# A change to a kernel

A Trainium2 kernel in Tile for eight cores. Each change is traced through the code before it is run; then its result is given, and at the end why.

## The inputs

From the reference program:

~~~python
D_MODEL = 1024
BATCH = 1
SEQ = 1024
DEPTH = 1
GRID_W = 64
CTX_LEN = 256
MLSTM_HEADS = 4
MLSTM_DH = 128
MLSTM_W = MLSTM_HEADS * MLSTM_DH
MLSTM_CHUNK = 64
QK_CONV = 3
N_GATES = 4 * MLSTM_HEADS
ATTN_HEADS = 8
KV_HEADS = 2
ATTN_DH = 64
ATTN_W = ATTN_HEADS * ATTN_DH
KV_W = KV_HEADS * ATTN_DH
GQA_GROUP = ATTN_HEADS // KV_HEADS
WINDOW = 128
ATTN_BLOCK = 128
ROPE_BASE = 10000.0
ROPE_AXIS_PAIRS = ATTN_DH // 4
MIX_W = MLSTM_W + ATTN_W
IN_SPLITS = (2 * MLSTM_W, 3 * MLSTM_W, 4 * MLSTM_W, 4 * MLSTM_W + N_GATES,
             4 * MLSTM_W + N_GATES + ATTN_W, 4 * MLSTM_W + N_GATES + ATTN_W + KV_W)
IN_COLS = 4 * MLSTM_W + N_GATES + ATTN_W + 2 * KV_W
D_FF = 2816
FFN_CONV = 3
EPS = 1e-6
kernel_name = 'hymba_mlstm_swa_convglu_dit'
_drawn_inputs = setup_float32
def setup_float32(seed: int = 0) -> dict:
    key = jax.random.key(0)
    ks = jax.random.split(key, 20)
    nrm = lambda k, shape, s: jax.random.normal(k, shape, jnp.float32) * s
    f_bias = jnp.linspace(3.0, 6.0, MLSTM_HEADS, dtype=jnp.float32)
    zero_h = jnp.zeros((MLSTM_HEADS,), jnp.float32)
    gate_base = jnp.stack([zero_h, f_bias, zero_h, f_bias]).reshape(-1)
    return {
        'x': nrm(ks[0], (BATCH, SEQ, D_MODEL), 1.0),
        'c': nrm(ks[1], (BATCH, D_MODEL), 1.0),
        'ctx': nrm(ks[2], (BATCH, CTX_LEN, D_MODEL), 1.0),
        'c_ctx': nrm(ks[3], (D_MODEL,), 1.0),
        'w_ada': nrm(ks[4], (DEPTH, D_MODEL, 6 * D_MODEL), 0.5 * D_MODEL ** -0.5),
        'b_ada': nrm(ks[5], (DEPTH, 6 * D_MODEL), 0.02),
        'norm_mix': 1.0 + nrm(ks[6], (DEPTH, D_MODEL), 0.02),
        'norm_ffn': 1.0 + nrm(ks[7], (DEPTH, D_MODEL), 0.02),
        'w_in': nrm(ks[8], (DEPTH, D_MODEL, IN_COLS), D_MODEL ** -0.5),
        'gate_b': gate_base[None, :] + nrm(ks[9], (DEPTH, N_GATES), 0.1),
        'qk_conv_w': nrm(ks[10], (DEPTH, QK_CONV, 2 * MLSTM_W), QK_CONV ** -0.5),
        'qk_conv_b': nrm(ks[11], (DEPTH, 2 * MLSTM_W), 0.02),
        'mlstm_norm': 1.0 + nrm(ks[12], (DEPTH, MLSTM_W), 0.02),
        'attn_sink': nrm(ks[13], (DEPTH, ATTN_HEADS), 0.5),
        'w_out': nrm(ks[14], (DEPTH, MIX_W, D_MODEL), MIX_W ** -0.5),
        'w_up': nrm(ks[15], (DEPTH, D_MODEL, 2 * D_FF), D_MODEL ** -0.5),
        'ffn_conv_w': nrm(ks[16], (DEPTH, FFN_CONV, D_FF), FFN_CONV ** -0.5),
        'ffn_conv_b': nrm(ks[17], (DEPTH, D_FF), 0.02),
        'w_down': nrm(ks[18], (DEPTH, D_FF, D_MODEL), D_FF ** -0.5),
        'final_norm': 1.0 + nrm(ks[19], (D_MODEL,), 0.02),
    }
def setup_float32(seed=0):
    import zlib
    import numpy as np
    out = dict(_drawn_inputs(seed))
    spreads = {}
    factors = {'ctx': 3.172,
     'norm_mix': 8.0,
     'norm_ffn': 8.0,
     'qk_conv_b': 173.944,
     'mlstm_norm': 32.398,
     'attn_sink': 8.0,
     'ffn_conv_b': 23.414,
     'final_norm': 22.655}
    for name, (base, spread) in spreads.items():
        noise = np.random.default_rng([zlib.crc32(name.encode()), seed]).standard_normal(out[name].shape)
        drawn = base * np.exp(spread * noise) if base else spread * noise
        out[name] = jnp.asarray(drawn.astype(out[name].dtype))
    for name, factor in factors.items():
        out[name] = (out[name] * factor).astype(out[name].dtype)
    return out
def setup_inputs():
    return {k: jnp.asarray(v).astype(jnp.bfloat16) for k, v in setup_float32(0).items()}
~~~

## The kernel

This version passes the check below. Parts that the changes do not touch are left out, as marked.

~~~python
import math
import numpy as np
from concourse import bass, mybir
from concourse.libnrt import PhysicalAddress, get_dma_mask_from_physical, logical_to_physical_core_id
FP = mybir.dt.float32
BF = mybir.dt.bfloat16
HF = mybir.dt.float16
AF = mybir.ActivationFunctionType
ALU = mybir.AluOpType
AX = mybir.AxisListType
GROUPS = [list(range(8))]
D = 1024
# ... lines 13 to 15 left out
NEG = -30000.0
LNC = math.log(0.25 * 128 ** -0.5)
# ... lines 18 to 20 left out
def _consts():
# ... lines 22 to 31 left out
    causal = np.where(a[:, None] <= a[None, :], 0.0, NEG)
    mprev = np.where(a[None, :] >= a[:, None], 0.0, NEG)
    mnext = np.where(a[None, :] <= a[:, None], 0.0, NEG)
    i2 = np.zeros((128, 128))
    for n in range(10):
        i2[n, n] = -1.0
        i2[32 + n, n] = -1.0
    cb = np.concatenate([i, jj, r, causal, mprev, mnext, i2, np.ones((128, 128))], 1).astype(bf)
# ... lines 40 to 49 left out
    rope = np.stack([cs, csf]).astype(np.float16)
    sp_ = np.zeros((2, 128, 128))
    for m in list(range(8)) + [14, 15]:
# ... lines 53 to 58 left out
    return cb, cf, rope, perm
def kernel(tc, ins, outs):
    nc = tc.nc
    v, s, g, pe, sp = nc.vector, nc.scalar, nc.gpsimd, nc.tensor, nc.sync
# ... lines 63 to 67 left out
    x, ctx, w_in = ins["x"], ins["ctx"], ins["w_in"]
    pid = sp.partition_id()
    dr = pid // 4
    hd = pid % 4
    gpid = g.partition_id()
    gdr = gpid // 4
    ghd = gpid % 4
# ... lines 75 to 86 stand in the diff
            return PS.tile([128, 512], BF, name="mmb", tag="mm")
        def big():
            return PS2.tile([128, 1024], FP, name="big")
        WU = 45056
        WID = [768, 640, 768, 640]
        BOF = [0]
        for b in range(8):
            BOF.append(BOF[-1] + 16 * WID[b // 2])
        wada = [ar.tile([128, 4, 768], BF, name=f"wada{i}", offset=i * 6144) for i in range(2)]
        xraw = [ar.tile([128, D], BF, name=f"xraw{i}", offset=12288 + 2048 * i) for i in range(2)]
        xhat = [ar.tile([128, D], HF, name=f"xhat{i}", offset=20480 + 2048 * i) for i in range(2)]
        hTc = ar.tile([128, 8, 256], HF, name="hTc", offset=24576)
        w_q = ar.tile([128, 8, 128], BF, name="w_q", offset=28672)
        w_k = ar.tile([128, 8, 128], BF, name="w_k", offset=30720)
        w_a = ar.tile([128, 8, 128], BF, name="w_a", offset=32768)
        w_t = ar.tile([128, 8, 194], BF, name="w_t", offset=34816)
        uq = ar.tile([128, 1026], HF, name="uq", offset=37920)
        uk = ar.tile([128, 1026], HF, name="uk", offset=40000)
        ukc = ar.tile([128, 258], HF, name="ukc", offset=42080)
        q_aug = ar.tile([64, 1024], HF, name="q_aug", offset=WU + BOF[5])
        k_aug = ar.tile([64, 1280], HF, name="k_aug", offset=WU + BOF[5] + 2048)
        ua = ar.tile([128, 1280], HF, name="ua", offset=WU + BOF[5] + 4608)
        qc = ar.tile([128, 1024], HF, name="qc", offset=WU + BOF[5] + 7168)
        hX = [ar.tile([128, 8, 4, 128], HF, name=f"hX{i}", offset=WU + BOF[6] + 8192 * i) for i in range(2)]
        cc2 = P.tile([128, 2, 8], BF, name="cc2")
        wav = ins["w_ada"][0].rearrange("(p j) c -> p j c", p=128)
        x_own = P.tile([128, D], BF, name="x_own")
        cb = P.tile([128, 1024], BF, name="cb")
        cf = P.tile([128, 384], FP, name="cf")
        permt = P.tile([128, 512], HF, name="permt")
        sv = P.tile([128, 128], BF, name="sv")
        sv2 = P.tile([128, 128], BF, name="sv2")
        rowv = P.tile([128, 4], BF, name="rowv")
        warm = P.tile([128, 1], FP, name="warm")
# ... lines 121 to 128 left out
        sp.dma_start(out=wada[0][:], in_=wav[:, 0:4, :])
        sp.dma_start(out=wada[1][:], in_=wav[:, 4:8, :])
        s.dma_start(out=cc2[:, 0], in_=ins["c"][0].rearrange("(p j) -> p j", p=128))
        s.dma_start(out=cc2[:, 1], in_=ins["c_ctx"][:].rearrange("(p j) -> p j", p=128))
        rows(s, sv, 0, ins["norm_mix"][0], 8)
        rows(s, sv, 108, ins["b_ada"][0], 6)
        sp.dma_start(out=x_own[:], in_=x[0, bass.ds(pid * 128, 128), :])
        sp.dma_start(out=cb[:], in_=cb_d[:, :])
        sp.dma_start(out=permt[:], in_=perm_d[bass.ds(dr, 1), :, :].rearrange("o p f -> (o p) f"))
        for n in range(2):
            sp.dma_start(out=xraw[n][:], in_=ctx[0, bass.ds((dr * (1 - 2 * n) + n) * 128, 128), :])
        sp.dma_start(out=w_t[:, :, 0:128], in_=wi[:, :, bass.ds(hd * 128 + 1024, 128)])
        sp.dma_start(out=w_t[:, :, 128:192], in_=wi[:, :, bass.ds(dr * 64 + 2704, 64)])
        sp.dma_start(out=w_t[:, :, 192:193], in_=wi[:, :, bass.ds(dr * 8 + hd + 2048, 1)])
        sp.dma_start(out=w_t[:, :, 193:194], in_=wi[:, :, bass.ds(dr * 8 + hd + 2052, 1)])
        sp.dma_start(out=w_k[:], in_=wi[:, :, bass.ds(hd * 128 + 512, 128)])
        sp.dma_start(out=cf[:], in_=cf_d[:, :])
        qkw = ins["qk_conv_w"][0].rearrange("t (a q) -> (t a) q", a=2)
        g.dma_start(out=sv2[8:14, :], in_=qkw[:, bass.ds(ghd * 128, 128)])
        g.dma_start(out=sv2[14:16, :], in_=ins["qk_conv_b"][0].rearrange("(a q) -> a q", a=2)[:, bass.ds(ghd * 128, 128)])
        gbv = ins["gate_b"][0].rearrange("(g h) -> g h", h=4)
        g.dma_start(out=rowv[0:1, 0:1], in_=ins["gate_b"][0:1, bass.ds(gdr * 8 + ghd, 1)])
        g.dma_start(out=rowv[0:1, 1:2], in_=ins["gate_b"][0:1, bass.ds(gdr * 8 + ghd + 4, 1)])
        g.dma_start(out=rowv[0:1, 2:3], in_=ins["attn_sink"][0:1, bass.ds(gpid, 1)])
        svf = P.tile([128, 128], BF, name="svf")
        v.memset(svf[:], 0.0)
        rows(g, svf, 8, ins["norm_ffn"][0], 8)
        rows(g, svf, 16, ins["ffn_conv_w"][0].rearrange("a b -> (a b)"), 66)
        rows(g, svf, 82, ins["ffn_conv_b"][0], 22)
        rows(g, svf, 104, ins["mlstm_norm"][0], 4)
        rows(g, sv2, 0, ins["final_norm"][:], 8)
        ident, jperm, rot, causal, mprev, mnext, i2, ones_b = (cb[:, 128 * i:128 * i + 128] for i in range(8))
        ident_f, tri_f, ones_f = (cf[:, 128 * i:128 * i + 128] for i in range(3))
        perm, svperm, identh, jh = (permt[:, 128 * i:128 * i + 128] for i in range(4))
        th = P.tile([128, 2, 8], FP, name="th")
        sc2 = P.tile([128, 2, 8], HF, name="sc2")
# ... lines 165 to 176 stand in the diff
        nmix, badaT = svT[:, 0:8], svT[:, 108:114]
        ada_s = P.tile([128, 12], FP, name="ada_s")
        v.tensor_tensor(ada_s[:].rearrange("p (i t) -> p i t", t=2), adap[:, 0:12].rearrange("p (i t) -> p i t", t=2),
                        badaT.unsqueeze(2).to_broadcast([128, 6, 2]), ALU.add)
        ada = P.tile([128, 8, 12], FP, name="ada")
# ... lines 182 to 187 left out
        mod = P.tile([128, 6, 8], FP, name="mod")
        v.scalar_tensor_tensor(mod[:, 0], adak(1, 0), 1.0, nmix, ALU.add, ALU.mult)
        v.tensor_copy(mod[:, 2], adak(0, 0))
        v.scalar_tensor_tensor(mod[:, 1], adak(1, 1), 1.0, nmix, ALU.add, ALU.mult)
        v.tensor_copy(mod[:, 3], adak(0, 1))
        nhalf = P.tile([128, 2], FP, name="nhalf")
        g.memset(nhalf[:], -0.5)
        mid = contextlib.ExitStack()
        M = mid.enter_context(tc.sbuf_pool(name="mid", bufs=1))
        junk = [ar.tile([128, D], BF, name=f"junk{i}", offset=WU + BOF[4] + 8192 + 2048 * i) for i in range(2)]
        stat = P.tile([128, 12], FP, name="stat")
        rst = P.tile([128, 12], FP, name="rst")
        def xnorm(src, dst, col, act):
            if act:
                s.activation(out=junk[0][:], in_=src[:], func=AF.Square, accum_out=stat[:, col:col + 1])
            else:
                v.scalar_tensor_tensor(junk[1][:], src[:], 1.0, src[:], ALU.mult, ALU.mult, accum_out=stat[:, col:col + 1])
            v.tensor_scalar(rst[:, col:col + 1], stat[:, col:col + 1], 1.0 / D, EPS, ALU.mult, ALU.add)
            g.tensor_tensor(rst[:, col:col + 1], rst[:, col:col + 1], nhalf[:, 0:1], ALU.pow)
            v.tensor_scalar(dst[:], src[:], rst[:, col:col + 1], None, ALU.mult)
        def modulate(out, in_, j, t, eng):
            if eng:
                v.tensor_scalar(out, in_, mod[:, t, j:j + 1], mod[:, 2 + t, j:j + 1], ALU.mult, ALU.add)
            else:
                s.activation(out=out, in_=in_, func=AF.Identity, scale=mod[:, t, j:j + 1], bias=mod[:, 2 + t, j:j + 1])
        xh_own = ar.tile([128, D], HF, name="xh_own", offset=16384)
        xnorm(x_own, xh_own, 10, True)
        xT = P.tile([128, 8, 128], BF, name="xT")
        ho = P.tile([128, 2, 8, 128], HF, name="ho")
        pps = [PS2.tile([128, 2, 512], HF, name="hop", tag="big") for _ in range(2)]
        for hf in range(2):
            for i in range(4):
                j = hf * 4 + i
                for o in range(2):
                    pe.transpose(pps[hf][:, o, 128 * i:128 * i + 128], xh_own[:, 128 * j:128 * j + 128], (identh, jh)[o])
        for hf in range(2):
# ... lines 224 to 227 left out
        with tc.collective(replica_groups=GROUPS, shared_outs=[hX[0][:], hX[1][:]], sems=2) as cc:
            for arm in tc.SwitchCoreId([mybir.EngineType.Pool], n=256):
                me = arm.logical % 8
                base = arm.logical - me
                for q in range(2):
                    tr = []
                    for d in range(8):
# ... lines 235 to 239 left out
                        tr.append(bass.RemoteDMATransfer(
                            dma_engine_mask=3 << e, srcs=[ho[:, o, 4 * q:4 * q + 4].rearrange("p a b -> p (a b)")],
                            dsts=[bass.Dst(hX[q][:, slot].rearrange("p a b -> p (a b)"), rid=pa.rid, pnc=pa.pnc,
                                           write_sem=cc.sems[q].sem)],
                            alu_op=bass.HOSTGEN_ALU_COPY))
# ... lines 245 to 247 left out
        for t, c0 in ((w_a, 0), (w_q, 0)):
            v.tensor_copy(t[:, 0, 0:1], ho[:, 0, 7, 0:1])
        sp.dma_start(out=w_a[:, :, 0:64], in_=wi[:, :, bass.ds(pid * 64 + 2064, 64)])
        sp.dma_start(out=w_a[:, :, 64:128], in_=wi[:, :, bass.ds(dr * 64 + 2576, 64)])
        sp.dma_start(out=w_q[:], in_=wi[:, :, bass.ds(hd * 128, 128)])
        rope = ar.tile([128, 2, 1024], HF, name="rope", offset=WU + BOF[3])
        sp.dma_start(out=rope[:].rearrange("p a b -> p (a b)"), in_=rope_d[bass.ds(dr, 1), :, :].rearrange("o p f -> (o p) f"))
        w_o = ar.tile([128, 8, 512], BF, name="w_o", offset=WU + BOF[4])
        sp.dma_start(out=w_o[:], in_=wi[:, :, 1536:2048])
        for n in range(2):
            xnorm(xraw[n], xhat[n], n, n == 0)
        for j2 in range(4):
            pp = mmh()
            for jj in range(2):
                for n in range(2):
                    pe.transpose(pp[:, 256 * jj + 128 * n:256 * jj + 128 * n + 128], xhat[n][:, 256 * j2 + 128 * jj:256 * j2 + 128 * jj + 128], perm)
            for jj in range(2):
                modulate(hTc[:, 2 * j2 + jj], pp[:, 256 * jj:256 * jj + 256], 2 * j2 + jj, 1, jj)
        def hsl(j, n):
# ... lines 267 to 281 stand in the diff
        nffn, fcw, fcb, mln = svF[:, 8:16], svF[:, 16:82], svF[:, 82:104], svF[:, 104:108]
        v1 = M.tile([128, 10, 129], HF, name="v1")
        va = M.tile([128, 10, 64], HF, name="va")
        gts = M.tile([128, 2, 10], FP, name="gts")
        g.memset(v1[:, :, 128:129], 1.0)
# ... lines 287 to 299 stand in the diff
            for i in range(2):
                n = 2 * n2 + i
                for j in range(8):
                    pe.matmul(pp[:, 194 * i:194 * i + 194], lhsT=hsl(j, n), rhs=w_t[:, j], start=(j == 0), stop=(j == 7))
            pv = pp[:, 0:388].rearrange("p (n c) -> p n c", n=2)
            s.copy(v1[:, 2 * n2:2 * n2 + 2, 0:128], pv[:, :, 0:128])
# ... lines 306 to 312 stand in the diff
            for i in range(4):
                j = hf * 4 + i
                pe.transpose(pp[:, 128 * i:128 * i + 128], x_own[:, 128 * j:128 * j + 128], ident)
            v.tensor_copy(xT[:, 4 * hf:4 * hf + 4].rearrange("p a b -> p (a b)"), pp[:])
        v.scalar_tensor_tensor(mod[:, 4], adak(4, 0), 1.0, nffn, ALU.add, ALU.mult)
        v.tensor_copy(mod[:, 5], adak(3, 0))
        gaf = P.tile([128, 2, 8], FP, name="gaf")
        v.tensor_copy(gaf[:, 0], adak(2, 0))
# ... lines 321 to 419 stand in the diff
        hb = P.tile([128, 2], FP, name="hb")
        v.tensor_scalar(hb[:], sv2T[:, 14:16], 0.5, None, ALU.mult)
        kc = M.tile([128, 1280], HF, name="kc")
        def conv(u, off, w, which, out):
            pp = mm()
            for i in range(3):
                pe.matmul(pp[:, 0:w], lhsT=dg[:, which * 3 + i], rhs=u[:, off + i:off + i + w], start=(i == 0), stop=(i == 2))
            tt = M.tile([128, 512], BF, name="ctmp", bufs=2)
# ... lines 428 to 482 stand in the diff
            for n in range(n0, min(9, n0 + 4)):
                pe.transpose(kp[:, 128 * (n - n0):128 * (n - n0) + 128], kc[:, 128 * n:128 * n + 128], identh)
            for n in range(n0, min(9, n0 + 4)):
                s.activation(out=kw[:, n], in_=kp[:, 128 * (n - n0):128 * (n - n0) + 128], func=AF.Identity, scale=wb[:, n:n + 1])
        qt = M.tile([128, 1024], HF, name="qt")
        sd = M.tile([128, 8, 128], BF, name="sd")
        for hf in range(2):
            v.tensor_tensor(qt[:, 512 * hf:512 * hf + 512], qc[:, 512 * hf:512 * hf + 512], ebc[:, 512 * hf:512 * hf + 512], ALU.mult)
            pp = mm()
# ... lines 492 to 495 left out
            v.tensor_tensor(sd[:, 4 * hf:4 * hf + 4].rearrange("p n t -> p (n t)"), pp[:],
                            dT[:, 4 * hf:4 * hf + 4].rearrange("p n t -> p (n t)"), ALU.mult)
        C = None
        for n in range(10):
            if n >= 2:
                m = n - 2
                hp = mm()
                pe.matmul(hp[:, 0:129], lhsT=sd[:, m], rhs=v1[:, n], start=True, stop=False)
                pe.matmul(hp[:, 0:129], lhsT=qt[:, 128 * m:128 * m + 128], rhs=Cb[:], start=False, stop=True)
                den = M.tile([128, 2], FP, name="den", bufs=2)
                v.tensor_scalar(den[:, 0:1], hp[:, 128:129], -1.0, emt[:, n:n + 1], ALU.mult, ALU.max)
                v.tensor_tensor(den[:, 0:1], den[:, 0:1], hp[:, 128:129], ALU.max)
                v.reciprocal(den[:, 1:2], den[:, 0:1])
                s.activation(out=ysend[:, m, 0:128], in_=hp[:, 0:128], func=AF.Identity, scale=den[:, 1:2])
            if n < 9:
                up = mm()
                pe.matmul(up[:, 0:129], lhsT=kw[:, n], rhs=v1[:, n], start=True, stop=True)
                Cn = M.tile([128, 129], FP, name="C", bufs=2)
                if n == 0:
                    v.tensor_copy(Cn[:], up[:, 0:129])
                else:
                    v.scalar_tensor_tensor(Cn[:], C[:], aa[:, n:n + 1], up[:, 0:129], ALU.mult, ALU.add)
                C = Cn
# ... lines 519 to 524 stand in the diff
            for j in range(8):
                pe.matmul(op[:, 128 * i:128 * i + 128], lhsT=w_o[:, j, 128 * i:128 * i + 128], rhs=ho[:, 0, j], start=(j == 0), stop=(j == 7))
        mlh = P.tile([128, 4], FP, name="mlh")
        v.tensor_scalar(mlh[:], mln, 0.5, None, ALU.mult)
        s.activation(out=og[:].rearrange("p a b -> p (a b)"), in_=op[:], func=AF.Tanh, scale=0.5)
# ... lines 530 to 551 stand in the diff
                me = arm.logical % 8
                base = arm.logical - me
                tr = []
                for d in range(8):
                    ph = logical_to_physical_core_id(base + d, arm.node_id_4)
# ... lines 557 to 560 left out
                    tr.append(bass.RemoteDMATransfer(
                        dma_engine_mask=3 << e, srcs=[ysend[:, src]],
                        dsts=[bass.Dst(r[:, me], rid=pa.rid, pnc=pa.pnc, write_sem=cc.sems[0].sem)],
                        alu_op=bass.HOSTGEN_ALU_COPY))
# ... lines 565 to 567 left out
        Fp_ = es.enter_context(tc.sbuf_pool(name="ffn", bufs=1, reuse_waits="tile"))
        y = Fp_.tile([128, 8, 128], BF, name="y", tag="Y")
        hp = mm()
        for h in range(4):
# ... lines 572 to 578 stand in the diff
                      start=True, stop=True)
        v.tensor_copy(y[:, 4:8].rearrange("p a b -> p (a b)"), ap_[:])
        sqh = Fp_.tile([128, 512], BF, name="sqh")
        s.activation(out=sqh[:], in_=hp[:], func=AF.Square)
        ssp = mm()
# ... lines 584 to 587 left out
        s.activation(out=rs[:], in_=ssp[:], func=AF.Ln, scale=1.0 / 128, bias=epsc[:])
        s.activation(out=rs[:], in_=rs[:], func=AF.Exp, scale=-0.5)
        yt = Fp_.tile([128, 512], FP, name="yt", tag="B")
        v.tensor_tensor(yt[:], hp[:], og[:].rearrange("p a b -> p (a b)"), ALU.mult)
        v.tensor_tensor(y[:, 0:4].rearrange("p a b -> p (a b)"), yt[:], rs[:], ALU.mult)
        x1 = Fp_.tile([128, 8, 128], FP, name="x1")
        sq1 = Fp_.tile([128, 8, 128], BF, name="sq1", tag="Cc")
        for hf in range(2):
            pp = mm()
            for i in range(4):
                d = hf * 4 + i
                for j in (4, 5, 6, 7, 0, 1, 2, 3):
                    pe.matmul(pp[:, 128 * i:128 * i + 128], lhsT=w_out[:, j, 128 * d:128 * d + 128], rhs=y[:, j], start=(j == 4), stop=(j == 3))
            for i in range(4):
                d = hf * 4 + i
                v.scalar_tensor_tensor(x1[:, d], pp[:, 128 * i:128 * i + 128], gaf[:, 0, d:d + 1], xT[:, d], ALU.mult, ALU.add)
            s.activation(out=sq1[:, 4 * hf:4 * hf + 4].rearrange("p a b -> p (a b)"),
                         in_=x1[:, 4 * hf:4 * hf + 4].rearrange("p a b -> p (a b)"), func=AF.Square)
        ssp = mm()
# ... lines 607 to 609 left out
        s.activation(out=rs1[:], in_=ssp[:, 0:128], func=AF.Ln, scale=1.0 / D, bias=epsc[:])
        s.activation(out=rs1[:], in_=rs1[:], func=AF.Exp, scale=-0.5)
        hx = Fp_.tile([128, 8, 130], HF, name="hx")
        t8 = Fp_.tile([128, 8, 128], FP, name="t8")
        v.tensor_tensor(t8[:], x1[:], rs1[:].unsqueeze(1).to_broadcast([128, 8, 128]), ALU.mult)
        for j in range(8):
            if j % 2:
                v.tensor_scalar(hx[:, j, 1:129], t8[:, j], mod[:, 4, j:j + 1], mod[:, 5, j:j + 1], ALU.mult, ALU.add)
            else:
                s.activation(out=hx[:, j, 1:129], in_=t8[:, j], func=AF.Identity, scale=mod[:, 4, j:j + 1], bias=mod[:, 5, j:j + 1])
        hs = Fp_.tile([128, 16], BF, name="hs")
        v.tensor_copy(hs[:, 0:8], hx[:, :, 1])
        v.tensor_copy(hs[:, 8:16], hx[:, :, 128])
        hal = Fp_.tile([128, 10, 16], BF, name="hal")
        v.memset(hal[:, 0:1], 0.0)
        v.memset(hal[:, 9:10], 0.0)
        with tc.collective(replica_groups=GROUPS, shared_outs=[hal[:, 1:9]], sems=1) as cc:
            inc = cc.remote_dma_broadcast_einops(hal[:, 1:9], hs[:], remote_sem=cc.sems[0], repeat="R p f -> S p R f")
# ... lines 628 to 634 stand in the diff
            b = max(k for k in range(4) if start[k] <= 128 * i)
            c0 = 128 * i - start[b]
            return w_up[2 * b + part][:, j, c0:c0 + 128]
        def up_val(i):
            pp = mm()
            for j in range(8):
                pe.matmul(pp[:, 0:128], lhsT=wslice(0, i, j), rhs=hx[:, j, 1:129], start=(j == 0), stop=(j == 7))
            s.copy(val[:, i], pp[:, 0:128])
        def up_a(i):
            pp = mm()
            for j in range(8):
                pe.matmul(pp[:, 0:130], lhsT=wslice(1, i, j), rhs=hx[:, j, :], start=(j == 0), stop=(j == 7))
            t0 = Fp_.tile([128, 128], FP, name="t0", bufs=3)
            s.activation(out=t0[:], in_=pp[:, 0:128], func=AF.Identity, scale=fcw[:, i:i + 1], bias=fcb[:, i:i + 1])
            t1 = Fp_.tile([128, 128], FP, name="t1", bufs=3)
            v.scalar_tensor_tensor(t1[:], pp[:, 1:129], fcw[:, 22 + i:23 + i], t0[:], ALU.mult, ALU.add)
            t2 = Fp_.tile([128, 128], FP, name="t2", bufs=3)
            v.scalar_tensor_tensor(t2[:], pp[:, 2:130], fcw[:, 44 + i:45 + i], t1[:], ALU.mult, ALU.add)
            t3 = Fp_.tile([128, 128], BF, name="t3", bufs=3)
            s.activation(out=t3[:], in_=t2[:], func=AF.Gelu_apprx_tanh)
            v.tensor_tensor(gg[:, i], t3[:], val[:, i], ALU.mult)
# ... lines 656 to 665 left out
        for d in range(8):
            v.tensor_scalar(fn[:, d], ident, sv2T[:, d:d + 1], None, ALU.mult)
        ssp = mm()
        outp = big()
        for d in range(8):
            pp = mm()
            for i in range(NF):
                pe.matmul(pp[:, 0:128], lhsT=w_dn[i // 11][:, i % 11, 128 * d:128 * d + 128], rhs=gg[:, i], start=(i == 0), stop=(i == NF - 1))
            v.scalar_tensor_tensor(x2[:, d], pp[:, 0:128], gaf[:, 1, d:d + 1], x1[:, d], ALU.mult, ALU.add)
# ... lines 675 to 699 left out
        sp.dma_start(out=ov[:, 0:4], in_=gout[:, 0:4])
        sp.dma_start(out=ov[:, 4:8], in_=gout[:, 4:8])
~~~

## The check

Each version is built for the chip and then run in the instruction-level simulator with its race detector on. The run must end, and the outputs must be finite and agree with the reference within bounds. A version can fail by a data race, a semaphore race, a deadlock, NaN or inf, wrong values, a read of memory that it has not written, or a refusal by the build. The simulator fills memory that was never written with NaN and refuses most reads of bytes that still belong to an earlier tile. Tile gives a tile its slot at its first write; tiles of one tag take their slots in the order in which the code first writes them, while other ready work may be reordered; a deadlock over slots is found when the kernel is built.

## Change 1, to the kernel above

~~~diff
--- before.py
+++ after.py
@@ -75,12 +75,16 @@
     import contextlib
     es = contextlib.ExitStack()
     with es:
+        es.enter_context(tc.manual_schedule(engines={mybir.EngineType.SP}))
         ar = es.enter_context(tc.sbuf_pool(name="arena", bufs=1))
         P = es.enter_context(tc.sbuf_pool(name="persist", bufs=1))
-        PS = es.enter_context(tc.psum_pool(name="ps", bufs=4))
+        PS = es.enter_context(tc.psum_pool(name="ps", bufs=3))
+        PS1 = es.enter_context(tc.psum_pool(name="ps1", bufs=1))
         PS2 = es.enter_context(tc.psum_pool(name="ps2", bufs=2))
         def mm():
             return PS.tile([128, 512], FP, name="mm")
+        def sm():
+            return PS1.tile([128, 512], FP, name="sm")
         def mmh():
             return PS.tile([128, 512], HF, name="mmh", tag="mm")
         def mmb():
@@ -165,12 +169,12 @@
         s.activation(out=th[:], in_=cc2[:], func=AF.Tanh, scale=0.5)
         v.tensor_scalar(th[:], th[:], 0.5, 0.5, ALU.mult, ALU.add)
         v.tensor_tensor(sc2[:], th[:], cc2[:], ALU.mult)
-        adap = mm()
+        adap = sm()
         for i in range(6):
             for j in range(8):
                 pe.matmul(adap[:, 2 * i:2 * i + 2], lhsT=wada[j // 4][:, j % 4, i * 128:(i + 1) * 128],
                           rhs=sc2[:, :, j], start=(j == 0), stop=(j == 7))
-        svp = mm()
+        svp = sm()
         pe.matmul(svp[:, 0:128], lhsT=sv[:], rhs=ident, start=True, stop=True)
         svT = P.tile([128, 128], FP, name="svT")
         v.tensor_copy(svT[:], svp[:, 0:128])
@@ -267,15 +271,15 @@
             return hTc[:, j, 128 * n:128 * n + 128] if n < 2 else hX[j // 4][:, n - 2, j % 4]
         def hblk(j, hf):
             return hX[j // 4][:, 4 * hf:4 * hf + 4, j % 4]
-        rowp = mm()
+        rowp = sm()
         pe.matmul(rowp[:, 0:4], lhsT=ones_b, rhs=rowv[:], start=True, stop=True)
         rowb = P.tile([128, 4], FP, name="rowb")
         v.tensor_copy(rowb[:], rowp[:, 0:4])
-        sv2p = mm()
+        sv2p = sm()
         pe.matmul(sv2p[:, 0:128], lhsT=sv2[:], rhs=svperm, start=True, stop=True)
         sv2T = P.tile([128, 16], FP, name="sv2T")
         v.tensor_copy(sv2T[:], sv2p[:, 0:16])
-        svfp = mm()
+        svfp = sm()
         pe.matmul(svfp[:, 0:128], lhsT=svf[:], rhs=ident, start=True, stop=True)
         svF = P.tile([128, 128], FP, name="svF")
         v.tensor_copy(svF[:], svfp[:, 0:128])
@@ -287,13 +291,17 @@
         for t, w in ((uq, 1026), (uk, 1026), (ukc, 258)):
             g.memset(t[:, 0:1], 0.0)
             g.memset(t[:, w - 1:w], 0.0)
-        def project(wt, hf):
+        def project(wt):
+            pp = big()
+            for hf in range(2):
+                for j in range(8):
+                    pe.matmul(pp[:, 512 * hf:512 * hf + 512].rearrange("p (a b) -> p a b", a=4), lhsT=wt[:, j], rhs=hblk(j, hf),
+                              start=(j == 0), stop=(j == 7))
+            return pp
+        def project_ctx(wt):
             pp = mm()
             for j in range(8):
-                if hf < 0:
-                    pe.matmul(pp[:, 0:256], lhsT=wt[:, j], rhs=hTc[:, j], start=(j == 0), stop=(j == 7))
-                else:
-                    pe.matmul(pp[:].rearrange("p (a b) -> p a b", a=4), lhsT=wt[:, j], rhs=hblk(j, hf), start=(j == 0), stop=(j == 7))
+                pe.matmul(pp[:, 0:256], lhsT=wt[:, j], rhs=hTc[:, j], start=(j == 0), stop=(j == 7))
             return pp
         def tokmajor(n2):
             pp = mm()
@@ -306,7 +314,7 @@
             v.tensor_copy(va[:, 2 * n2:2 * n2 + 2, :], pv[:, :, 128:192])
             v.tensor_copy(gts[:, :, 2 * n2:2 * n2 + 2].rearrange("p g n -> p n g"), pv[:, :, 192:194])
         tokmajor(0)
-        pp = project(w_k, -1)
+        pp = project_ctx(w_k)
         s.copy(ukc[:, 1:257], pp[:, 0:256])
         for hf in range(2):
             pp = mmb()
@@ -321,99 +329,22 @@
         v.tensor_copy(gaf[:, 1], adak(5, 0))
         for n2 in range(1, 5):
             tokmajor(n2)
-        pp = project(w_a, -1)
+        pp = project_ctx(w_a)
         v.tensor_copy(k_aug[0:64, 0:256], pp[64:128, 0:256])
-        z = M.tile([128, 10], FP, name="z")
-        az = M.tile([128, 10], FP, name="az")
-        lsf = M.tile([128, 10], FP, name="lsf")
-        v.tensor_scalar(z[:], gts[:, 1], rowb[:, 1:2], None, ALU.add)
-        v.scalar_tensor_tensor(az[:], z[:], -1.0, z[:], ALU.mult, ALU.max)
-        s.activation(out=az[:], in_=az[:], func=AF.Exp, scale=-1.0)
-        s.activation(out=az[:], in_=az[:], func=AF.Ln, bias=1.0)
-        v.scalar_tensor_tensor(lsf[:], z[:], 0.0, az[:], ALU.min, ALU.subtract)
-        zero11 = M.tile([128, 11], FP, name="zero11")
-        v.memset(zero11[:], 0.0)
-        pre = M.tile([128, 11], FP, name="pre")
-        v.memset(pre[:, 0:1], 0.0)
-        v.tensor_tensor_scan(pre[:, 1:11], lsf[:], zero11[:, 0:10], 0.0, ALU.add, ALU.add)
-        Fp = mm()
-        pe.matmul(Fp[:, 0:10], lhsT=tri_f, rhs=lsf[:], start=True, stop=False)
-        pe.matmul(Fp[:, 0:10], lhsT=ones_f, rhs=pre[:, 0:10], start=False, stop=True)
-        F = M.tile([128, 10], FP, name="F")
-        v.tensor_copy(F[:], Fp[:, 0:10])
-        gp = M.tile([128, 128], FP, name="gp")
-        v.memset(gp[:], 0.0)
-        v.scalar_tensor_tensor(gp[:, 0:10], gts[:, 0], rowb[:, 0:1], F[:], ALU.add, ALU.subtract)
-        gT = mm()
-        pe.transpose(gT[:, 0:128], gp[:], ident_f)
-        mrow = M.tile([128, 128], FP, name="mrow")
-        gTs = M.tile([128, 128], FP, name="gTs")
-        v.tensor_copy(gTs[:], gT[:, 0:128])
-        v.tensor_tensor_scan(mrow[:], gTs[:], gTs[:], -3.0e38, ALU.max, ALU.max)
-        dcm = M.tile([128, 10], FP, name="dcm")
-        v.tensor_scalar(dcm[:], ident_f[:, 0:10], mrow[:, 127:128], None, ALU.mult)
-        cmp_ = mm()
-        pe.matmul(cmp_[:, 0:10], lhsT=ones_f, rhs=dcm[:], start=True, stop=True)
-        cms = M.tile([128, 10], FP, name="cms")
-        v.tensor_copy(cms[:], cmp_[:, 0:10])
-        mh = M.tile([128, 11], FP, name="mh")
-        v.memset(mh[:, 0:1], 0.0)
-        v.tensor_tensor_scan(mh[:, 1:11], cms[:], cms[:], 0.0, ALU.max, ALU.max)
-        mhd = M.tile([128, 10], FP, name="mhd")
-        mhc = M.tile([128, 1], FP, name="mhc")
-        v.scalar_tensor_tensor(mhd[:], mh[:, 0:10], 1.0, ident_f[:, 0:10], ALU.mult, ALU.mult, accum_out=mhc[:])
-        mrel = M.tile([128, 128], FP, name="mrel")
-        v.tensor_scalar(mrel[:], mrow[:], mhc[:], 0.0, ALU.subtract, ALU.max)
-        hilo = M.tile([128, 128], BF, name="hilo")
-        v.memset(hilo[:], 0.0)
-        v.tensor_copy(hilo[0:32, :], mrel[0:32, :])
-        v.tensor_tensor(hilo[32:64, :], mrel[0:32, :], hilo[0:32, :], ALU.subtract)
-        mrT = mm()
-        pe.transpose(mrT[:, 0:128], mrel[:], ident_f)
-        emt = M.tile([128, 10], FP, name="emt")
-        v.tensor_tensor(emt[:], F[:], mh[:, 0:10], ALU.add)
-        v.tensor_tensor(emt[:], mrT[:, 0:10], emt[:], ALU.add)
-        lnc = P.tile([128, 1], FP, name="lnc")
-        v.memset(lnc[:], LNC)
-        db = M.tile([128, 10], FP, name="db")
-        wb = M.tile([128, 10], FP, name="wb")
-        aa = M.tile([128, 10], FP, name="aa")
-        v.scalar_tensor_tensor(db[:], gp[:, 0:10], LNC, mh[:, 0:10], ALU.add, ALU.subtract)
-        v.tensor_tensor(wb[:], gp[:, 0:10], mh[:, 1:11], ALU.subtract)
-        v.tensor_tensor(aa[:], mh[:, 0:10], mh[:, 1:11], ALU.subtract)
-        s.activation(out=emt[:], in_=emt[:], func=AF.Exp, scale=-1.0)
-        s.activation(out=wb[:], in_=wb[:], func=AF.Exp, bias=lnc[:])
-        s.activation(out=aa[:], in_=aa[:], func=AF.Exp)
-        sel = M.tile([128, 8, 128], BF, name="sel")
-        v.tensor_copy(sel[:], i2[:, 2:10].unsqueeze(2).to_broadcast([128, 8, 128]))
-        ebc = M.tile([128, 1024], BF, name="ebc")
-        dT = M.tile([128, 8, 128], BF, name="dT")
-        for hf in range(2):
-            ep = mm()
-            for i in range(4):
-                n = hf * 4 + i
-                pe.matmul(ep[:, 128 * i:128 * i + 128], lhsT=sel[:, n], rhs=hilo[:], start=True, stop=True)
-            s.activation(out=ebc[:, hf * 512:hf * 512 + 512], in_=ep[:], func=AF.Exp)
-            dp = mm()
-            for i in range(4):
-                n = hf * 4 + i
-                pe.matmul(dp[:, 128 * i:128 * i + 128], lhsT=sel[:, n], rhs=hilo[:], start=True, stop=False)
-                pe.matmul(dp[:, 128 * i:128 * i + 128], lhsT=ident, rhs=causal, start=False, stop=True)
-            for i in range(4):
-                n = hf * 4 + i
-                s.activation(out=dT[:, n], in_=dp[:, 128 * i:128 * i + 128], func=AF.Exp, bias=db[:, n + 2:n + 3])
+        pp = project(w_a)
+        rp = big()
         for hf in range(2):
             c0 = 512 * hf
-            pp = project(w_a, hf)
-            s.copy(ua[:, c0:c0 + 512], pp[:])
-            rp = mm()
-            pe.matmul(rp[:], lhsT=rot, rhs=ua[:, c0:c0 + 512], start=True, stop=True)
-            t1 = M.tile([128, 512], HF, name="rt1", bufs=2)
-            t2 = M.tile([128, 512], HF, name="rt2", bufs=2)
-            v.tensor_tensor(t1[:], ua[:, c0:c0 + 512], rope[:, 0, c0:c0 + 512], ALU.mult)
-            v.tensor_tensor(t2[:], rp[:], rope[:, 1, c0:c0 + 512], ALU.mult)
-            v.tensor_tensor(q_aug[:, c0:c0 + 512], t1[0:64], t2[0:64], ALU.add)
-            v.tensor_tensor(k_aug[:, 256 + c0:768 + c0], t1[64:128], t2[64:128], ALU.add)
+            s.copy(ua[:, c0:c0 + 512], pp[:, c0:c0 + 512])
+            pe.matmul(rp[:, c0:c0 + 512], lhsT=rot, rhs=ua[:, c0:c0 + 512], start=True, stop=True)
+        t1 = M.tile([128, 1024], HF, name="rt1")
+        t2 = M.tile([128, 1024], HF, name="rt2")
+        for hf in range(2):
+            c0 = 512 * hf
+            v.tensor_tensor(t1[:, c0:c0 + 512], ua[:, c0:c0 + 512], rope[:, 0, c0:c0 + 512], ALU.mult)
+            v.tensor_tensor(t2[:, c0:c0 + 512], rp[:, c0:c0 + 512], rope[:, 1, c0:c0 + 512], ALU.mult)
+            v.tensor_tensor(q_aug[:, c0:c0 + 512], t1[0:64, c0:c0 + 512], t2[0:64, c0:c0 + 512], ALU.add)
+            v.tensor_tensor(k_aug[:, 256 + c0:768 + c0], t1[64:128, c0:c0 + 512], t2[64:128, c0:c0 + 512], ALU.add)
         dg = M.tile([128, 6, 128], BF, name="dg")
         for i in range(6):
             v.tensor_scalar(dg[:, i], ident, sv2T[:, 8 + i:9 + i], None, ALU.mult)
@@ -428,55 +359,98 @@
             s.activation(out=tt[:, 0:w], in_=pp[:, 0:w], func=AF.Tanh, scale=0.5, bias=hb[:, which:which + 1])
             v.tensor_scalar(tt[:, 0:w], tt[:, 0:w], 1.0, None, ALU.add)
             v.scalar_tensor_tensor(out, pp[:, 0:w], sv2T[:, 14 + which:15 + which], tt[:, 0:w], ALU.add, ALU.mult)
-        for hf in range(2):
-            pp = project(w_k, hf)
-            s.copy(uk[:, 1 + 512 * hf:513 + 512 * hf], pp[:])
-        for hf in range(2):
-            pp = project(w_q, hf)
-            s.copy(uq[:, 1 + 512 * hf:513 + 512 * hf], pp[:])
+        pp = project(w_k)
+        s.copy(uk[:, 1:513], pp[:, 0:512])
+        v.tensor_copy(uk[:, 513:1025], pp[:, 512:1024])
+        pp = project(w_q)
+        s.copy(uq[:, 1:513], pp[:, 0:512])
+        v.tensor_copy(uq[:, 513:1025], pp[:, 512:1024])
         conv(ukc, 0, 256, 1, kc[:, 0:256])
         for hf in range(2):
             conv(uk, 512 * hf, 512, 1, kc[:, 256 + 512 * hf:768 + 512 * hf])
         for hf in range(2):
             conv(uq, 512 * hf, 512, 0, qc[:, 512 * hf:512 + 512 * hf])
+        with tc.high_priority():
+            z = M.tile([128, 10], FP, name="z")
+            az = M.tile([128, 10], FP, name="az")
+            lsf = M.tile([128, 10], FP, name="lsf")
+            v.tensor_scalar(z[:], gts[:, 1], rowb[:, 1:2], None, ALU.add)
+            v.scalar_tensor_tensor(az[:], z[:], -1.0, z[:], ALU.mult, ALU.max)
+            s.activation(out=az[:], in_=az[:], func=AF.Exp, scale=-1.0)
+            s.activation(out=az[:], in_=az[:], func=AF.Ln, bias=1.0)
+            v.scalar_tensor_tensor(lsf[:], z[:], 0.0, az[:], ALU.min, ALU.subtract)
+            zero11 = M.tile([128, 11], FP, name="zero11")
+            v.memset(zero11[:], 0.0)
+            pre = M.tile([128, 11], FP, name="pre")
+            v.memset(pre[:, 0:1], 0.0)
+            v.tensor_tensor_scan(pre[:, 1:11], lsf[:], zero11[:, 0:10], 0.0, ALU.add, ALU.add)
+            Fp = sm()
+            pe.matmul(Fp[:, 0:10], lhsT=tri_f, rhs=lsf[:], start=True, stop=False)
+            pe.matmul(Fp[:, 0:10], lhsT=ones_f, rhs=pre[:, 0:10], start=False, stop=True)
+            F = M.tile([128, 10], FP, name="F")
+            v.tensor_copy(F[:], Fp[:, 0:10])
+            gp = M.tile([128, 128], FP, name="gp")
+            v.memset(gp[:], 0.0)
+            v.scalar_tensor_tensor(gp[:, 0:10], gts[:, 0], rowb[:, 0:1], F[:], ALU.add, ALU.subtract)
+            gT = sm()
+            pe.transpose(gT[:, 0:128], gp[:], ident_f)
+            mrow = M.tile([128, 128], FP, name="mrow")
+            gTs = M.tile([128, 128], FP, name="gTs")
+            v.tensor_copy(gTs[:], gT[:, 0:128])
+            v.tensor_tensor_scan(mrow[:], gTs[:], gTs[:], -3.0e38, ALU.max, ALU.max)
+            dcm = M.tile([128, 10], FP, name="dcm")
+            v.tensor_scalar(dcm[:], ident_f[:, 0:10], mrow[:, 127:128], None, ALU.mult)
+            cmp_ = sm()
+            pe.matmul(cmp_[:, 0:10], lhsT=ones_f, rhs=dcm[:], start=True, stop=True)
+            cms = M.tile([128, 10], FP, name="cms")
+            v.tensor_copy(cms[:], cmp_[:, 0:10])
+            mh = M.tile([128, 11], FP, name="mh")
+            v.memset(mh[:, 0:1], 0.0)
+            v.tensor_tensor_scan(mh[:, 1:11], cms[:], cms[:], 0.0, ALU.max, ALU.max)
+            mhd = M.tile([128, 10], FP, name="mhd")
+            mhc = M.tile([128, 1], FP, name="mhc")
+            v.scalar_tensor_tensor(mhd[:], mh[:, 0:10], 1.0, ident_f[:, 0:10], ALU.mult, ALU.mult, accum_out=mhc[:])
+            mrel = M.tile([128, 128], FP, name="mrel")
+            v.tensor_scalar(mrel[:], mrow[:], mhc[:], 0.0, ALU.subtract, ALU.max)
+            hilo = M.tile([128, 128], BF, name="hilo")
+            v.memset(hilo[:], 0.0)
+            v.tensor_copy(hilo[0:32, :], mrel[0:32, :])
+            v.tensor_tensor(hilo[32:64, :], mrel[0:32, :], hilo[0:32, :], ALU.subtract)
+            mrT = sm()
+            pe.transpose(mrT[:, 0:128], mrel[:], ident_f)
+            emt = M.tile([128, 10], FP, name="emt")
+            v.tensor_tensor(emt[:], F[:], mh[:, 0:10], ALU.add)
+            v.tensor_tensor(emt[:], mrT[:, 0:10], emt[:], ALU.add)
+            lnc = P.tile([128, 1], FP, name="lnc")
+            v.memset(lnc[:], LNC)
+            db = M.tile([128, 10], FP, name="db")
+            wb = M.tile([128, 10], FP, name="wb")
+            aa = M.tile([128, 10], FP, name="aa")
+            v.scalar_tensor_tensor(db[:], gp[:, 0:10], LNC, mh[:, 0:10], ALU.add, ALU.subtract)
+            v.tensor_tensor(wb[:], gp[:, 0:10], mh[:, 1:11], ALU.subtract)
+            v.tensor_tensor(aa[:], mh[:, 0:10], mh[:, 1:11], ALU.subtract)
+            s.activation(out=emt[:], in_=emt[:], func=AF.Exp, scale=-1.0)
+            s.activation(out=wb[:], in_=wb[:], func=AF.Exp, bias=lnc[:])
+            s.activation(out=aa[:], in_=aa[:], func=AF.Exp)
+            sel = M.tile([128, 8, 128], BF, name="sel")
+            v.tensor_copy(sel[:], i2[:, 2:10].unsqueeze(2).to_broadcast([128, 8, 128]))
+            ebc = M.tile([128, 1024], BF, name="ebc")
+            dT = M.tile([128, 8, 128], BF, name="dT")
+            for hf in range(2):
+                ep = mm()
+                for i in range(4):
+                    n = hf * 4 + i
+                    pe.matmul(ep[:, 128 * i:128 * i + 128], lhsT=sel[:, n], rhs=hilo[:], start=True, stop=True)
+                s.activation(out=ebc[:, hf * 512:hf * 512 + 512], in_=ep[:], func=AF.Exp)
+                dp = mm()
+                for i in range(4):
+                    n = hf * 4 + i
+                    pe.matmul(dp[:, 128 * i:128 * i + 128], lhsT=sel[:, n], rhs=hilo[:], start=True, stop=False)
+                    pe.matmul(dp[:, 128 * i:128 * i + 128], lhsT=ident, rhs=causal, start=False, stop=True)
+                for i in range(4):
+                    n = hf * 4 + i
+                    s.activation(out=dT[:, n], in_=dp[:, 128 * i:128 * i + 128], func=AF.Exp, bias=db[:, n + 2:n + 3])
         ysend = P.tile([128, 8, 192], BF, name="ysend")
-        for n in range(8):
-            sc_ = big()
-            q = q_aug[:, 128 * n:128 * n + 128]
-            lo = 0 if n else 128
-            hi = 640 if n < 7 else 512
-            pe.matmul(sc_[:, lo:lo + 256], lhsT=q, rhs=k_aug[:, 0:256], start=True, stop=True)
-            if n:
-                pe.matmul(sc_[:, 256:384], lhsT=q, rhs=k_aug[:, 128 + 128 * n:256 + 128 * n], start=True, stop=False)
-                pe.matmul(sc_[:, 256:384], lhsT=ident, rhs=mprev, start=False, stop=True)
-            pe.matmul(sc_[:, 384:512], lhsT=q, rhs=k_aug[:, 256 + 128 * n:384 + 128 * n], start=True, stop=True)
-            if n < 7:
-                pe.matmul(sc_[:, 512:640], lhsT=q, rhs=k_aug[:, 384 + 128 * n:512 + 128 * n], start=True, stop=False)
-                pe.matmul(sc_[:, 512:640], lhsT=ident, rhs=mnext, start=False, stop=True)
-            st = M.tile([128, 4], FP, name="ast", bufs=4)
-            v.tensor_reduce(st[:, 0:1], sc_[:, lo:hi], AX.X, ALU.max)
-            v.tensor_scalar(st[:, 1:2], st[:, 0:1], rowb[:, 2:3], -1.0, ALU.max, ALU.mult)
-            pr = M.tile([128, 640], HF, name="pr", bufs=2)
-            s.activation(out=pr[:, lo:hi], in_=sc_[:, lo:hi], func=AF.Exp, bias=st[:, 1:2], accum_out=st[:, 2:3])
-            s.activation(out=st[:, 3:4], in_=rowb[:, 2:3], func=AF.Exp, bias=st[:, 1:2])
-            v.tensor_tensor(st[:, 2:3], st[:, 2:3], st[:, 3:4], ALU.add)
-            v.reciprocal(st[:, 3:4], st[:, 2:3])
-            ptp = PS.tile([128, 1024], HF, name="ptp", tag="mm")
-            for c0 in range(lo, hi, 128):
-                pe.transpose(ptp[:, c0:c0 + 128], pr[:, c0:c0 + 128], identh)
-            pt = M.tile([128, 640], HF, name="pt", bufs=2)
-            md = lo + (hi - lo) // 256 * 128
-            v.tensor_copy(pt[:, lo:md], ptp[:, lo:md])
-            s.copy(pt[:, md:hi], ptp[:, md:hi])
-            yp = mm()
-            cl = list(range(lo, hi, 128))
-            for i, c0 in enumerate(cl):
-                if c0 - lo < 256:
-                    key = (c0 - lo) // 128
-                else:
-                    key = 2 + n + (c0 - 384) // 128
-                pe.matmul(yp[:, 0:64], lhsT=pt[:, c0:c0 + 128], rhs=va[:, key], start=(i == 0), stop=(i == len(cl) - 1))
-            v.tensor_scalar(ysend[:, n, 128:192], yp[:, 0:64], st[:, 3:4], None, ALU.mult)
         kw = M.tile([128, 9, 128], BF, name="kw")
         for n0 in range(0, 9, 4):
             kp = mmh()
@@ -519,6 +493,43 @@
                 if n >= 1:
                     Cb = M.tile([128, 129], BF, name="Cb", bufs=2)
                     g.tensor_copy(Cb[:], C[:])
+        for n in range(8):
+            sc_ = big()
+            q = q_aug[:, 128 * n:128 * n + 128]
+            lo = 0 if n else 128
+            hi = 640 if n < 7 else 512
+            pe.matmul(sc_[:, lo:lo + 256], lhsT=q, rhs=k_aug[:, 0:256], start=True, stop=True)
+            if n:
+                pe.matmul(sc_[:, 256:384], lhsT=q, rhs=k_aug[:, 128 + 128 * n:256 + 128 * n], start=True, stop=False)
+                pe.matmul(sc_[:, 256:384], lhsT=ident, rhs=mprev, start=False, stop=True)
+            pe.matmul(sc_[:, 384:512], lhsT=q, rhs=k_aug[:, 256 + 128 * n:384 + 128 * n], start=True, stop=True)
+            if n < 7:
+                pe.matmul(sc_[:, 512:640], lhsT=q, rhs=k_aug[:, 384 + 128 * n:512 + 128 * n], start=True, stop=False)
+                pe.matmul(sc_[:, 512:640], lhsT=ident, rhs=mnext, start=False, stop=True)
+            st = M.tile([128, 4], FP, name="ast", bufs=4)
+            v.tensor_reduce(st[:, 0:1], sc_[:, lo:hi], AX.X, ALU.max)
+            v.tensor_scalar(st[:, 1:2], st[:, 0:1], rowb[:, 2:3], -1.0, ALU.max, ALU.mult)
+            pr = M.tile([128, 640], HF, name="pr", bufs=2)
+            s.activation(out=pr[:, lo:hi], in_=sc_[:, lo:hi], func=AF.Exp, bias=st[:, 1:2], accum_out=st[:, 2:3])
+            s.activation(out=st[:, 3:4], in_=rowb[:, 2:3], func=AF.Exp, bias=st[:, 1:2])
+            v.tensor_tensor(st[:, 2:3], st[:, 2:3], st[:, 3:4], ALU.add)
+            v.reciprocal(st[:, 3:4], st[:, 2:3])
+            ptp = PS.tile([128, 1024], HF, name="ptp", tag="mm")
+            for c0 in range(lo, hi, 128):
+                pe.transpose(ptp[:, c0:c0 + 128], pr[:, c0:c0 + 128], identh)
+            pt = M.tile([128, 640], HF, name="pt", bufs=2)
+            md = lo + (hi - lo) // 256 * 128
+            v.tensor_copy(pt[:, lo:md], ptp[:, lo:md])
+            s.copy(pt[:, md:hi], ptp[:, md:hi])
+            yp = sm()
+            cl = list(range(lo, hi, 128))
+            for i, c0 in enumerate(cl):
+                if c0 - lo < 256:
+                    key = (c0 - lo) // 128
+                else:
+                    key = 2 + n + (c0 - 384) // 128
+                pe.matmul(yp[:, 0:64], lhsT=pt[:, c0:c0 + 128], rhs=va[:, key], start=(i == 0), stop=(i == len(cl) - 1))
+            v.tensor_scalar(ysend[:, n, 128:192], yp[:, 0:64], st[:, 3:4], None, ALU.mult)
         og = P.tile([128, 4, 128], BF, name="og")
         op = mm()
         for i in range(4):
@@ -530,22 +541,32 @@
         for i in range(4):
             v.tensor_scalar(og[:, i], og[:, i], 1.0, mlh[:, i:i + 1], ALU.add, ALU.mult)
         w_out = ar.tile([128, 8, D], BF, name="w_out", offset=WU + BOF[8])
-        sp.dma_start(out=w_out[:], in_=ins["w_out"][0].rearrange("(j p) c -> p j c", p=128))
         w_up = []
+        wov = ins["w_out"][0].rearrange("(j p) c -> p j c", p=128)
         wuv = ins["w_up"][0].rearrange("(j p) c -> p j c", p=128)
+        wdv = ins["w_down"][0].rearrange("(i p) c -> p i c", p=128)
+        w_dn = [ar.tile([128, 11, D], BF, name=f"w_dn{b}", offset=b * 22528) for b in range(2)]
         start = [0, 768, 1408, 2176]
         for b in range(8):
+            w_up.append(ar.tile([128, 8, WID[b // 2]], BF, name=f"w_up{b}", offset=WU + BOF[b]))
+        bulk = []
+        def chained(out, in_, after=None):
+            i = sp.dma_start(out=out, in_=in_)
+            deps = [bulk[-2].ins.name] if len(bulk) >= 2 else []
+            if after is not None:
+                deps.append(after.ins.name)
+            for nm in deps:
+                tc.add_manual_dep(i.ins, nm, mybir.DependencyInfo(mybir.DependencyClass.Sync, mybir.DependencyReason.DATA))
+            bulk.append(i)
+        def load_up(b, after=None):
             w = WID[b // 2]
             c0 = start[b // 2] + (DFF if b % 2 == 0 else 0)
-            t = ar.tile([128, 8, w], BF, name=f"w_up{b}", offset=WU + BOF[b])
-            sp.dma_start(out=t[:], in_=wuv[:, :, c0:c0 + w])
-            w_up.append(t)
-        w_dn = []
-        wdv = ins["w_down"][0].rearrange("(i p) c -> p i c", p=128)
-        for b in range(2):
-            t = ar.tile([128, 11, D], BF, name=f"w_dn{b}", offset=b * 22528)
-            sp.dma_start(out=t[:], in_=wdv[:, 11 * b:11 * b + 11, :])
-            w_dn.append(t)
+            for hf in range(2):
+                chained(w_up[b][:, 4 * hf:4 * hf + 4], wuv[:, 4 * hf:4 * hf + 4, c0:c0 + w], after)
+        for hf in range(2):
+            chained(w_out[:, 4 * hf:4 * hf + 4], wov[:, 4 * hf:4 * hf + 4])
+        for b in range(5):
+            load_up(b)
         r = P.tile([128, 8, 192], BF, name="r")
         with tc.collective(replica_groups=GROUPS, shared_outs=[r[:]], sems=1) as cc:
             for arm in tc.SwitchCoreId([mybir.EngineType.Pool], n=256):
@@ -572,7 +593,8 @@
             pe.matmul(hp[:, 128 * h:128 * h + 128], lhsT=r[:, h, 0:128], rhs=ident, start=True, stop=False)
             pe.matmul(hp[:, 128 * h:128 * h + 128], lhsT=r[:, 4 + h, 0:128], rhs=jperm, start=False, stop=True)
         ra = Fp_.tile([128, 8, 64], BF, name="ra")
-        v.tensor_copy(ra[:], r[:, :, 128:192])
+        got = v.tensor_copy(ra[:], r[:, :, 128:192])
+        load_up(5, got)
         ap_ = mm()
         for h in range(4):
             pe.matmul(ap_[:, 128 * h:128 * h + 128], lhsT=ra[:, 2 * h:2 * h + 2].rearrange('p a b -> p (a b)'), rhs=(ident if h < 2 else jperm),
@@ -628,7 +650,13 @@
             cc.wait_inc(cc.sems[0], inc, acquire=[hal[:, 1:9]])
         pv_ = v.partition_id()
         v.tensor_copy(hx[:, :, 0], hal[:, bass.ds(pv_, 1), 8:16].rearrange("p o f -> p (o f)"))
-        v.tensor_copy(hx[:, :, 129], hal[:, bass.ds(pv_ + 2, 1), 0:8].rearrange("p o f -> p (o f)"))
+        halo = v.tensor_copy(hx[:, :, 129], hal[:, bass.ds(pv_ + 2, 1), 0:8].rearrange("p o f -> p (o f)"))
+        load_up(6, halo)
+        load_up(7)
+        for b in range(2):
+            for c0 in range(0, 11, 3):
+                c1 = min(11, c0 + 3)
+                chained(w_dn[b][:, c0:c1], wdv[:, 11 * b + c0:11 * b + c1, :])
         val = Fp_.tile([128, NF, 128], BF, name="val")
         gg = Fp_.tile([128, NF, 128], BF, name="gg")
         def wslice(part, i, j):
~~~

### Trace

1. The diff, hunk by hunk.
 - Pools: SP becomes manually scheduled. `ps` drops from 4 to 3 slots of tag `mm`. A new pool `ps1` has `bufs=1`, and a new helper `sm()` returns a `[128, 512]` FP tile named `sm`.
 - Adaptation: `adap` and `svp` move from `mm()` to `sm()`.
 - Rows: `rowp`, `sv2p` and `svfp` move to `sm()`.
 - `project` now fills a two-bank `big()` tile. `project_ctx` is the context half.
 - The gate block moves below the convolutions under `tc.high_priority()`. `Fp`, `gT`, `cmp_` and `mrT` become `sm()`.
 - Rope: `t1` and `t2` become `[128, 1024]` with one slot each. `rp` is a `big()`.
 - Attention moves after the state loop, and `yp` becomes `sm()`.
 - Weight loads: DMAs in pieces, chained by manual dependencies. Some of them follow `got` and `halo`.

2. PSUM space. `mm` takes 3 slots × 1 bank, `sm` takes 1, and `big` takes 2 slots × 4096 bytes, which is 4 banks. The sum is 3 + 1 + 4 = 8, and the Trainium skill's PSUM page gives 8 banks of 2 KiB per partition. `ptp`, `[128, 1024]` HF, is 2048 bytes and still fits an `mm` slot. Space holds.

3. SP in program order. Does any early SP DMA wait for a later one? The DMAs up to `cf` fill fresh tiles. `w_a` and `w_q` wait for `v.tensor_copy(t[:, 0, 0:1], ho[:, 0, 7, 0:1])`. That needs `xh_own`, which comes from `x_own`, and `identh` and `jh`, which come from `permt`. Both were loaded earlier on SP. The weight loads follow `w_o` and its reader `op`. `load_up(5, got)` waits for `r`, and the remote transfers that fill `r` are built in a Pool arm. Nothing printed makes Pool wait for a later SP DMA. The output DMAs come last. No cycle shows here.

4. The chain itself. `bulk[-2].ins.name` exists only from the third piece, and the guard `len(bulk) >= 2` covers the first two. Pieces run `w_out` (2), `w_up0` to `w_up4` (10), `w_up5` (2), `w_up6` and `w_up7` (4), then `w_dn` (4 + 4, with `c0` of 0, 3, 6, 9 and a last slice 9:11). Every edge points backwards in code order, so the edges alone make no loop. All bytes of `w_dn[b][:, 0:11]` are covered.

5. Arena overlap. BOF is 0, 12288, 24576, 34816, 45056, 57344, 69632, 79872, 90112. `w_up5` covers 57344 to 69632 past `WU`, over `q_aug`, `k_aug`, `ua` and `qc`. Their readers stand before `load_up(5, got)` in the code. `w_up6` and `w_up7` cover `hX`, which is last read by `project(w_q)`. `w_up4` covers `w_o` and `junk`, and `op` reads `w_o` before the load. The order of the code agrees with the reuse everywhere.

6. Now the single slot of `sm`, first trip. `adap = sm()` is first written by the matmul of i = 0, j = 0: `pe.matmul(adap[:, 2 * i:2 * i + 2], ...)`. The loop runs to i = 5, columns 10:12, with 48 matmuls in all. `adap` now owns the only slot of `ps1`. Next comes `svp = sm()` with the same tag, and its first write is `pe.matmul(svp[:, 0:128], lhsT=sv[:], rhs=ident, ...)`. When is `adap` free?

7. Its reader in the print is `v.tensor_tensor(ada_s[:]..., adap[:, 0:12]..., badaT.unsqueeze(2)..., ALU.add)`, which stands below the `svp` lines. Its other operand is `badaT = svT[:, 108:114]`, and `svT` is written by `v.tensor_copy(svT[:], svp[:, 0:128])`. So the read of `adap` needs `svT`. `svT` needs the matmul into `svp`. That matmul needs the slot. The slot is released only after the last access of `adap`, which is that same read or a later one.

8. Can anything break the circle? Could `svp` be written first, being ready earlier? Tiles of one tag are first written in code order, and `adap` comes first. Could `svp` take another slot? `bufs=1` leaves none, and both tiles come from the same call with the same name. Could the `adap` read come early? `badaT` is its direct operand. Before the change, `mm` with 4 slots held `adap` and `svp` side by side, so the circle did not exist. The lines left out after `ada` cannot release `adap` before the printed read. The circle closes on every schedule.

9. Other `sm` uses, briefly. `rowp`, `sv2p` and `svfp` are each copied to SBUF straight after their matmul, so each frees the slot before the next. `Fp` is copied into `F`, `gT` into `gTs`, `cmp_` into `cms`, and `mrT` is consumed by `emt`, whose inputs `F` and `mh` are already in SBUF. `yp` is consumed by one `tensor_scalar` whose scalar `st[:, 3:4]` does not depend on a later `sm` tile. With one slot these run one after another without a circle.

10. `big` with two slots: `pp = project(w_a)` and `rp` are both live. `rp` needs `ua`, copied from `pp`, and two slots exist. Then `project(w_k)` takes the slot of `pp` after its copies to `ua`. The copies `uk[:, 513:1025]` from columns 512:1024 match 512 wide, on VectorE reading PSUM, which is legal. The attention `sc_` tiles rotate one at a time.

11. Moved names: `ebc`, `dT`, `wb`, `emt`, `aa` and `lnc` are still defined above `kw`, `qt`, `sd` and the state loop. `ysend` is allocated before that loop. Reads follow writes.

12. Weighing. The riskier-looking parts, the SP chain and the arena reuse, close. The slot circle between `adap` and `svp` is certain, independent of data and timing, and is met while slots are given out at build. The forecast is a deadlock over the one `sm` slot.

Verdict before the run: it deadlocks (chance of passing: 3 in 100).

### Result

The version deadlocked.

~~~text
concourse.bass_interp.DeadlockException: Deadlock detected!
Tile sm_232 (needed by I-233, InstMatmult from kernel.py::178) is waiting for a slot of tag 'sm' (without tag= or offset=, a tile's tag is its name) of pool 'ps1' (bufs=1); all of that tag's slots are held by sm_183.
Tile mmh_846 (needed by I-847, InstMatmult from kernel.py::267) is waiting for a slot of tag 'mm' of pool 'ps' (bufs=3); all of that tag's slots are held by mmh_825, mmh_832, mmh_839.
If the tiles on a line above must be live at the same time, raise bufs= for their tag or give some of them another tag.
Core 0, ins I-235, InstTensorCopy from kernel.py::180 deadlocked waiting for instruction I-233, InstMatmult from kernel.py::178 to complete in instruction I-235
Core 0, ins I-237, InstTensorTensor from kernel.py::183 deadlocked waiting for instruction I-235, InstTensorCopy from kernel.py::180 to complete in instruction I-237
Core 0, ins I-242, InstRemoteDMABroadcastHostgenTriggerAnt from kernel.py::187 deadlocked waiting for instruction I-237, InstTensorTensor from kernel.py::183 to complete in instruction I-242
Core 0, ins I-243, InstRemoteWaitInc from kernel.py::188 deadlocked waiting for instruction I-242, InstRemoteDMABroadcastHostgenTriggerAnt from kernel.py::187 to complete in instruction I-243
Core 0, ins I-245, InstTensorScalarPtr from kernel.py::193 deadlocked waiting for instruction I-235, InstTensorCopy from kernel.py::180 to complete in instruction I-245
Core 0, ins I-245, InstTensorScalarPtr from kernel.py::193 deadlocked waiting for instruction I-243, InstRemoteWaitInc from kernel.py::188 to complete in instruction I-245
Core 0, ins I-246, InstTensorCopy from kernel.py::194 deadlocked waiting for instruction I-243, InstRemoteWaitInc from kernel.py::188 to complete in instruction I-246
Core 0, ins I-247, InstTensorScalarPtr from kernel.py::195 deadlocked waiting for instruction I-235, InstTensorCopy from kernel.py::180 to complete in instruction I-247
[cut]
~~~

## Trying a fix

Steps 6 to 8 found it: `sm_232` is `svp`, held back at line 178, and `sm_183` is `adap`, the sole slot's holder; `I-235` is the `svT` copy and `I-237` the `ada_s` read. Finishing `svp` first breaks the circle and keeps one slot. The message is cut.

~~~diff
--- before.py
+++ after.py
@@ -170,4 +170,8 @@
         v.tensor_scalar(th[:], th[:], 0.5, 0.5, ALU.mult, ALU.add)
         v.tensor_tensor(sc2[:], th[:], cc2[:], ALU.mult)
+        svp = sm()
+        pe.matmul(svp[:, 0:128], lhsT=sv[:], rhs=ident, start=True, stop=True)
+        svT = P.tile([128, 128], FP, name="svT")
+        v.tensor_copy(svT[:], svp[:, 0:128])
         adap = sm()
         for i in range(6):
@@ -175,8 +179,4 @@
                 pe.matmul(adap[:, 2 * i:2 * i + 2], lhsT=wada[j // 4][:, j % 4, i * 128:(i + 1) * 128],
                           rhs=sc2[:, :, j], start=(j == 0), stop=(j == 7))
-        svp = sm()
-        pe.matmul(svp[:, 0:128], lhsT=sv[:], rhs=ident, start=True, stop=True)
-        svT = P.tile([128, 128], FP, name="svT")
-        v.tensor_copy(svT[:], svp[:, 0:128])
         nmix, badaT = svT[:, 0:8], svT[:, 108:114]
         ada_s = P.tile([128, 12], FP, name="ada_s")
~~~

`svp` is released by the copy to `svT`, which needs only `sv` and `ident`; `adap` then takes the slot, and its printed reader has `svT` ready. PSUM stays at 3 + 1 + 4 = 8 banks. The wait of `mmh_846` should clear once `mod` exists, as `modulate` frees the `mm` slots. The risk left is a hidden fault in the SP order, the chained loads or a left-out reader; the printed uses close, so passing is likelier. Chance of passing: 80 in 100.

The patched version passed the check.

The pass confirms that the order of `svp` and `adap` was the only fault the check meets; the patched version was not run on a chip. The patch cures the circle and keeps the single `sm` slot. It gives up an overlap: the `adap` matmuls now wait for the `svT` copy, and so for `sv` and `cb`. Putting `svp` in an `mm` slot would also break the circle, but it was not tried. The SP order and the chained loads passed only together with the rest.

## Why change 1 failed

Tiles of one tag share its `bufs` slots and are first written in code order, as the check states. So with `bufs=1` no use of a tile may need anything computed from a later tile of that tag. The four `mm` slots before the change left room for both tiles. With the `svT` copy placed first, each of the two is finished with the slot without needing the other to hold it.

On a chip. The build stops while the instructions are being ordered, so no program exists and nothing reaches a chip.

The trace in hindsight. The forecast was right. Step 7 decided it, finding that the reader of `adap` also needs `svT`; step 8 showed that one slot leaves no way out. Step 3 rested partly on left-out lines, saying "Nothing printed makes Pool wait for a later SP DMA". The patched version keeps the SP order, the chained loads and the other `sm` tiles, so its pass settles for the simulator the doubts of steps 3, 4, 5, 9 and 10.

To carry over. When tiles move to a tag with `bufs=1`, check for each pair whether any use of the first also needs something computed from the second; if so, either the second must be finished before the first is written, or the two must be live together and one slot deadlocks.
